# A change to a kernel

A Trainium2 kernel in Tile. Each change is traced through the code before it is run; then its result is given, and at the end why.

## The inputs

From the reference program:

~~~python
D_MODEL = 1024
BATCH = 1
SEQ = 2048
DEPTH = 2
DEC_BATCH = 1
DEC_SEQ = 512
PAST_LEN = 128
HEAD_DIM = 64
N_HEADS = D_MODEL // HEAD_DIM
N_KV_HEADS = N_HEADS // 4
GROUP = N_HEADS // N_KV_HEADS
ATTN_WIDTH = N_HEADS * HEAD_DIM
KV_WIDTH = N_KV_HEADS * HEAD_DIM
ATTN_IN_WIDTH = 2 * ATTN_WIDTH + 2 * KV_WIDTH
WINDOW = 128
BLOCK = 128
NUM_BUCKETS = 32
MAX_DISTANCE = 128
N_FGROUPS = 4
FGROUP_CH = D_MODEL // N_FGROUPS
FOURIER_WIDTH = D_MODEL
RMS_EPS = 1e-6
N_MIXERS = 2
N_ATTN_LAYERS = (DEPTH + 1) // 2
N_FOURIER_LAYERS = DEPTH // 2
kernel_name = "hybrid_window_gqa_fnet_encoder"
_drawn_inputs = setup_inputs
def setup_inputs(seed: int = 0) -> dict:
    key = jax.random.key(seed)
    ks = jax.random.split(key, 12)
    f32 = jnp.float32
    return {
        "x_prompt": jax.random.normal(ks[0], (BATCH, SEQ, D_MODEL), f32),
        "x_sample": jax.random.normal(ks[1], (DEC_BATCH, DEC_SEQ, D_MODEL), f32),
        "rel_bias": 0.5 * jax.random.normal(ks[2], (NUM_BUCKETS, N_HEADS), f32),
        "attn_norm": 1.0 + 0.02 * jax.random.normal(ks[3], (N_ATTN_LAYERS, D_MODEL), f32),
        "attn_w_in": jax.random.normal(ks[4], (N_ATTN_LAYERS, D_MODEL, ATTN_IN_WIDTH), f32) * D_MODEL ** -0.5,
        "attn_w_out": jax.random.normal(ks[5], (N_ATTN_LAYERS, ATTN_WIDTH, D_MODEL), f32) * ATTN_WIDTH ** -0.5,
        "attn_sink": 0.5 * jax.random.normal(ks[6], (N_ATTN_LAYERS, N_HEADS), f32),
        "fourier_norm": 1.0 + 0.02 * jax.random.normal(ks[7], (N_FOURIER_LAYERS, D_MODEL), f32),
        "fourier_w_gate": jax.random.normal(ks[8], (N_FOURIER_LAYERS, D_MODEL, FOURIER_WIDTH), f32) * D_MODEL ** -0.5,
        "fourier_w_out": jax.random.normal(ks[9], (N_FOURIER_LAYERS, FOURIER_WIDTH, D_MODEL), f32) * FOURIER_WIDTH ** -0.5,
        "final_norm": 1.0 + 0.02 * jax.random.normal(ks[10], (D_MODEL,), f32),
    }
def setup_inputs(seed=0):
    import zlib
    import numpy as np
    out = dict(_drawn_inputs(seed))
    spreads = {}
    factors = {'attn_norm': 8.0, 'attn_sink': 8.0, 'fourier_norm': 36.032, 'final_norm': 8.532}
    for name, (base, spread) in spreads.items():
        noise = np.random.default_rng([zlib.crc32(name.encode()), seed]).standard_normal(out[name].shape)
        drawn = base * np.exp(spread * noise) if base else spread * noise
        out[name] = __import__('jax').numpy.asarray(drawn.astype(out[name].dtype))
    for name, factor in factors.items():
        out[name] = (out[name] * factor).astype(out[name].dtype)
    return out
~~~

## The kernel

This version passes the check below. Parts that the changes do not touch are left out, as marked.

~~~python
import math
from collections import namedtuple
from contextlib import ExitStack
import concourse.bass as bass
from concourse import mybir
from concourse.masks import make_identity
from concourse._compat import with_exitstack
F32 = mybir.dt.float32
F32R = mybir.dt.float32r
BF16 = mybir.dt.bfloat16
I32 = mybir.dt.int32
AF = mybir.ActivationFunctionType
ALU = mybir.AluOpType
PSUM = bass.MemoryType.PSUM
ISSUE = mybir.DependencyInfo(mybir.DependencyClass.NoSync, mybir.DependencyReason.DATA)
DRAM = bass.MemoryType.DRAM
P = 128
D = 1024
SEQ = 2048
# ... lines 20 to 27 left out
LINE = 512
LATE = (8, 9)
AGAIN = (0, 10, 11, 12)
CH = 512
CHUNKS = [(2048, SEQ, T), (0, 0, SEQ), (512, 0, SEQ), (1024, 0, SEQ), (1536, 0, SEQ)]
def f32(ap):
    return ap.bitcast(F32)
@with_exitstack
def encoder(
    ctx, tc, x, xT, w_in, w_out, rel_bias, sink, g0, onehot, w_gate, w_fout, g1, gf, chan, tabs, mirror, y_prompt, y_sample
):
    nc = tc.nc
    PE, ACT, DVE, POOL, SP = nc.tensor, nc.scalar, nc.vector, nc.gpsimd, nc.sync
    cpool = ctx.enter_context(tc.tile_pool(name="cpool", bufs=1))
    main = ctx.enter_context(tc.tile_pool(name="main", bufs=1))
    xp = ctx.enter_context(tc.tile_pool(name="xp", bufs=1))
# ... lines 44 to 50 stand in the diff
    POOL.memset(mhalf, -0.5)
    g0s = cpool.tile([P, KD], F32, name="g0s")
    ACT.dma_start(g0s, g0.rearrange("(k p) -> p k", p=P))
    x1d = dram.tile([T, D], F32, name="x1d")
    s2d = [dram.tile([n, D], F32, name=f"s2d{i}") for i, n in enumerate((SEQ, DEC))]
    odd = dram.tile([3, 2, P, D], F32, name="odd")
    gsd = dram.tile([4, P, D], F32, name="gsd")
    wsd = [dram.tile([P, 2, D], F32R, name=f"wsd{i}") for i in range(28)]
    evd = dram.tile([3, 2, P, D], F32, name="evd")
    sumd = [[dram.tile([P, 2, 512], F32, name=f"sumd{r}_{k}") for k in range(4)] for r in range(2)]
    b21d = [dram.tile([P, 2, 512], F32R, name=f"b21d{k}") for k in range(4)]
    fbd = [dram.tile([P, 2, 512], F32R, name=f"fbd{k}") for k in range(KD)]
# ... lines 63 to 69 stand in the diff
        return main.tile(shape, dtype, align_bytes=LINE, tag="hT", bufs=8, name=name)
    def inv_rms(ss, n, name, place=lambda ins: None):
        inv = main.tile([P, 8], F32, tag="inv", bufs=2, name=name)
        place(DVE.tensor_scalar(inv[:, :n], ss[:, :n], 1.0 / D, EPS, ALU.mult, ALU.add))
        POOL.tensor_tensor(inv[:, :n], inv[:, :n], mhalf[:, :n], ALU.pow)
        return inv
    def matmul3(out, a, b, start, stop, more=False):
        for i, j in ((0, 0), (0, 1), (1, 0)):
            pe(PE.matmul(out, a[i], b[j], start=start and i + j == 0, stop=stop and i == 1, skip_group_check=more))
# ... lines 79 to 85 left out
    def load_w(c, n, name, lo_engine=None, late=None, w32=None):
        w = wp.tile([P, 2, D], F32R, align_bytes=LINE, tag="w", bufs=4, name=f"w{name}")
        if c == 1 and n in AGAIN:
            w32 = xtile([P, D], F32, f"w32{name}")
            SP.dma_start(w32, w_in[n])
            ACT.copy(w[:, 0], w32)
            DVE.tensor_tensor(w[:, 1], w32, f32(w[:, 0]), ALU.subtract)
# ... lines 93 to 99 left out
        ACT.copy(w[:, 0], w32)
        if lo_engine is None:
            for i in range(4):
                cs = slice(i * 256, i * 256 + 256)
                POOL.tensor_tensor(w[:, 1, cs], w32[:, cs], f32(w[:, 0, cs]), ALU.subtract)
        else:
            lo_engine.tensor_tensor(w[:, 1], w32, f32(w[:, 0]), ALU.subtract)
# ... lines 107 to 113 left out
    def seq(engine, ins):
        after(ins, chain.get(engine))
        chain[engine] = ins
        return ins
    def pe(ins):
        return seq(PE, ins) if PE in chain else ins
    def attention_phase():
        with ExitStack() as es:
            ap = es.enter_context(tc.tile_pool(name="attn", bufs=1))
            spsum = es.enter_context(tc.tile_pool(name="spsum", bufs=1, space=PSUM))
            stage.append(lambda name: wp.tile([P, D], F32, align_bytes=LINE, tag="uT", bufs=8, name=name))
            stage.append(lambda name: xtile([P, D], F32, name))
            def stats(c):
                tok, lo_t, hi_t = CHUNKS[c]
                nt = min(640, hi_t - tok) // P
                ss = main.tile([P, 8], F32, tag="ss", bufs=2, name=f"ss{c}")
                xs = []
                def one(i):
                    if i:
                        sq = ACT.activation(xs[i - 1], xs[i - 1], AF.Square, accum_out=ss[:, i - 1 : i])
                        if c > 1:
                            seq(ACT, sq)
                        else:
                            after(sq, last_exp[0])
                    if i < nt:
                        xs.append(xtile([P, D], F32, f"xs{c}_{i}"))
                        after(SP.dma_start(xs[i], x[tok + i * P : tok + (i + 1) * P, :]), last_exp[0])
                return [lambda i=i: one(i) for i in range(nt + 1)] + [
                    lambda: inv_rms(ss, nt, f"inv{c}", lambda ins: seq(DVE, ins) if c > 1 else None)
                ]
            def spread(c, inv, place=None):
# ... lines 145 to 150 left out
                for i0 in range(0, nt, 4):
                    m = min(4, nt - i0)
                    ps = bank(f"ib{c}_{i0}") if place is None else place
                    for i in range(m):
                        PE.transpose(ps[:, i * P : (i + 1) * P], inv[:, i0 + i : i0 + i + 1].to_broadcast([P, P]), ident)
                    ACT.copy(invb[:, i0 * P : (i0 + m) * P], ps[:, : m * P])
                return invb
            def make_h(c, invb, between={}):
# ... lines 159 to 161 left out
                for k in range(KD):
                    if invb is None:
                        if k % 2 == 0:
                            xk2 = wp.tile([P, 2, CH], F32, align_bytes=LINE, tag="uT", bufs=8, name=f"xk{c}_{k}")
# ... lines 166 to 172 left out
                    h = main.tile([P, 2, CH], F32R, align_bytes=LINE, tag="hT", bufs=8, name=f"h{c}_{k}")
                    gk = g0s[:, k : k + 1]
                    hi = ACT.activation(h[:, 0, :], xk[:, :CH], AF.Copy, scale=gk)
                    lo = DVE.scalar_tensor_tensor(h[:, 1, :], xk[:, :CH], gk, f32(h[:, 0, :]), ALU.mult, ALU.subtract)
                    after(hi, last_u[0])
                    after(lo, last_u[1])
# ... lines 179 to 181 left out
                    if n > CH:
                        if k % 4 == 0:
                            hl = ap.tile([P, 4, 2, P], F32R, align_bytes=LINE, tag="qab", bufs=2, name=f"hl{c}_{k}")
                        ACT.activation(hl[:, k % 4, 0], xk[:, CH:], AF.Copy, scale=gk)
                        DVE.scalar_tensor_tensor(
                            hl[:, k % 4, 1], xk[:, CH:], gk, f32(hl[:, k % 4, 0]), ALU.mult, ALU.subtract
# ... lines 188 to 192 left out
            ps = bank("idle")
            for i in range(WARM):
                PE.matmul(ps, idle[:, :P], idle, start=True, stop=True)
            last_u = [None, None]
            wk = wp.tile([P, 2, D], F32R, align_bytes=LINE, tag="w", bufs=4, name="wk0_0")
            wk32 = stage[0]("w32k0_0")
            def half(i):
                cs = slice(i * 512, i * 512 + 512)
                (SP, ACT)[i].dma_start(wk32[:, cs], w_in[8, :, cs])
                return lambda: (
                    tc.keep_in_program_order(ACT.copy(wk[:, 0, cs], wk32[:, cs])),
                    DVE.tensor_tensor(wk[:, 1, cs], wk32[:, cs], f32(wk[:, 0, cs]), ALU.subtract),
# ... lines 205 to 209 left out
            def bias_rows():
# ... lines 211 to 216 left out
                bp = bank("bp")
                PE.matmul(bp[:NH], rb, oh, start=True, stop=True)
                brow = ap.tile([NH, 512], F32, tag="tmp", bufs=2, name="brow")
                DVE.tensor_copy(brow, bp[:NH])
                POOL.dma_start(rowd, brow)
                sk = ap.tile([P, NH], F32, tag="sk", name="sk")
                SP.dma_start(sk, bass.AP(sink.tensor, sink.offset, [[0, P], [1, NH]]))
# ... lines 224 to 230 stand in the diff
                    DVE.memset(s[:, cs], 0.0)
            kall = ap.tile([P, 4, 2, 768], F32R, align_bytes=LINE, name="kwin")
            kwin = [kall[:, g] for g in range(4)]
            vblk = {}
            last_exp, last_evac, last_mul, last_lo = [None], [None], [None], [None]
# ... lines 236 to 239 left out
            def kv_proj(c, hs, halo, norms=None, early=None):
# ... lines 241 to 248 left out
                def evac_k(t, ps, n, wc):
                    ps = scaled(ps, invb, f"k{t}")
                    for j in range(2):
                        kw = kwin[2 * t + j]
                        sp = ps[j * 64 : j * 64 + 64, :n]
                        cs = slice(wc, wc + n)
                        for rows in (slice(0, 64), slice(64, 128)):
                            ACT.copy(kw[rows, 0, cs], sp)
                            DVE.tensor_tensor(kw[rows, 1, cs], sp, f32(kw[rows, 0, cs]), ALU.subtract)
                wk = early or [load_w(c, 8 + t, f"k{c}_{t}", DVE) for t in range(2)]
                def wslice(w, k, c0, n):
                    hi, lo = w[k // 4]
                    ks = slice((k % 4) * 256 + c0, (k % 4) * 256 + c0 + n)
                    return hi[:, ks], lo[:, ks]
                def cols(h, c0, n):
                    return h[0][:, c0 : c0 + n], h[1][:, c0 : c0 + n]
                kps = [spt[1 + t][:, :n] for t in range(2)]
                for k in range(KD):
# ... lines 267 to 273 stand in the diff
                    ACT.copy(kh, ps)
                wv = []
                if norms is not None:
                    wv.append(load_w(c, 10, f"v{c}_0", DVE))
                    inv = norms()
                else:
# ... lines 280 to 285 left out
                for i0 in range(0, len(blocks), 4):
                    group = blocks[i0 : i0 + 4]
                    ps = [bank(f"vp{c}_{i0}_{i}")[:, :256] for i in range(len(group))]
                    for k in range(KD):
                        for i, (src, c0, b) in enumerate(group):
                            matmul3(ps[i], cols(src[k], c0, P), wslice(wv, k, 0, 256), k == 0, k == KD - 1)
                        if norms is not None and k == 4:
                            invb = spread(c, inv, spt[0])
                    for i, (src, c0, b) in enumerate(group):
                        v = ap.tile([P, 4, 2, HD], F32R, align_bytes=LINE, tag="v", bufs=6, name=f"v{c}_{b}")
# ... lines 296 to 301 left out
                        DVE.scalar_tensor_tensor(v[:, :, 1, :], vp, sc, f32(v[:, :, 0, :]), ALU.mult, ALU.subtract)
                        vblk[b] = v
                if norms is not None:
                    for t in range(2):
                        evac_k(t, kps[t], n, own0 + P)
                if halo:
                    pt = bank(f"kht{c}")[:, :256]
# ... lines 309 to 315 stand in the diff
                steps = []
                st = {}
                def fetch():
                    for which, n in (("q", p), ("g", 12 + p)):
                        st["w32" + which] = fetch_w(n, f"{which}{c}_{p}")
                def load():
                    for which, n in (("q", p), ("g", 12 + p)):
                        st[which] = load_w(c, n, f"{which}{c}_{p}", None if p else DVE, w32=st.get("w32" + which))
                def mm(which, k):
                    if k == 0:
                        st["ps" + which] = bank(f"{which}p{c}_{p}")
                    ks = slice(k * P, (k + 1) * P)
                    w = st[which]
                    matmul3(st["ps" + which], (w[0][:, ks], w[1][:, ks]), hs[k], k == 0, k == KD - 1)
                def evac_q():
                    ps = scaled(st["psq"], invb, f"q{p}")
                    qab = ap.tile([P, 2, CH], F32R, align_bytes=LINE, tag="qab", bufs=2, name=f"qab{c}_{p}")
                    seq(ACT, ACT.activation(qab[:, 0], ps, AF.Copy, scale=-0.125))
                    lo = DVE.scalar_tensor_tensor(qab[:, 1], ps, -0.125, f32(qab[:, 0]), ALU.mult, ALU.subtract)
                    seq(DVE, lo)
                    res["q"] = qab
                def evac_g():
                    ps = scaled(st["psg"], invb, f"g{p}")
                    th = ap.tile([P, CH], F32, tag="tmp", bufs=2, name=f"th{c}_{p}")
                    seq(ACT, ACT.activation(th, ps, AF.Tanh, scale=0.5))
                    s = ap.tile([P, CH], F32, tag="s", bufs=2, name=f"s{c}_{p}")
                    seq(DVE, DVE.scalar_tensor_tensor(s, th, 1.0, ps, ALU.add, ALU.mult))
                    res["s"] = s
                def one(which, evac, k):
                    mm(which, k)
                    if k == KD - 1:
                        if c == p == 0 and which == "g":
                            late.append(evac)
                        else:
                            evac()
                for which, evac in (("q", evac_q), ("g", evac_g)):
                    steps += [lambda which=which, evac=evac, k=k: one(which, evac, k) for k in range(KD)]
                return fetch, load, steps
            def attention(c, p, res, uTs):
                tok, lo_t, hi_t = CHUNKS[c]
                g = p // 2
                st = {}
                def start(behind=None):
# ... lines 359 to 364 left out
                    st["bias"] = bt
                    uT = wp.tile([P, 2, CH], F32R, align_bytes=LINE, tag="uT", bufs=8, name=f"uT{c}_{p}")
                    uTs.append((uT[:, 0], uT[:, 1]))
                    st["uT"] = uT
                def sinks():
                    ends = ACT.copy(
                        st["bias"][:, :, 0:386:385], sk[:, 2 * p : 2 * p + 2, None].to_broadcast([P, 2, 2])
                    )
                    if p:
                        seq(ACT, ends)
                def span(b):
                    gb = tok // P + b
                    k0 = 1 if tok + b * P == lo_t else 0
                    k1 = 2 if tok + (b + 1) * P == hi_t else 3
                    return gb, k0, k1
                def scores(b, banks):
                    gb, k0, k1 = span(b)
                    for i, (qp, kp) in enumerate(((0, 0), (0, 1), (1, 0))):
                        for j in range(2):
                            rows = slice(64 * j, 64 * j + 64)
                            pe(PE.matmul(
                                banks[j][:, 2 + k0 * P : 2 + k1 * P],
                                res["q"][rows, qp, b * P : (b + 1) * P],
                                kwin[g][rows, kp, b * P + k0 * P : b * P + k1 * P],
                                start=i == 0,
                                stop=i == 2,
                            ))
                    for j in range(2):
                        st["ps", b, j] = banks[j]
                def edges(b):
                    gb, k0, k1 = span(b)
                    return (1 + k0 * P, 386) if k1 == 3 else (0, 1 + k1 * P)
                def biased(b, j):
                    e0, e1 = edges(b)
                    ps = st.pop(("ps", b, j))
                    s = st[b, j] = ap.tile([P, 388], F32, tag="S", bufs=5, name=f"S{c}_{p}_{b}_{j}")
                    seq(DVE, DVE.tensor_tensor_reduce(
                        out=s[:, e0:e1], in0=ps[:, 1 + e0 : 1 + e1], in1=st["bias"][:, j, 386 - e1 : 386 - e0][:, ::-1],
                        scale=1.0, scalar=3.0e38, op0=ALU.add, op1=ALU.min, accum_out=s[:, 386:387],
                    ))
                def exps(b, j):
                    e0, e1 = edges(b)
                    s = st[b, j]
                    last_exp[0] = seq(ACT, ACT.activation(
                        s[:, e0:e1], s[:, e0:e1], AF.Exp, bias=s[:, 386:387], scale=-1.0, accum_out=s[:, 387:388]
                    ))
                def divide(b, j):
                    gb, k0, k1 = span(b)
                    s = st[b, j]
                    ks, den = slice(1 + k0 * P, 1 + k1 * P), s[:, 387:388]
                    seq(DVE, DVE.reciprocal(den, den))
                    if j > b % 2:
                        seq(ACT, ACT.activation(s[:, ks], s[:, ks], AF.Copy, scale=den))
                    elif c:
# ... lines 419 to 445 stand in the diff
                    out = st["av"] = bank(f"av{c}_{p}_{b}")
                    by_b = out.rearrange("p (b c) -> p b c", b=2)
                    todo = [(gb, slice(1, 4, 2), by_b), (gb + 1, slice(2, 5, 2), by_b)]
                    if k0 == 0:
                        todo.append((gb - 1, 0, out[:, :256]))
                    if k1 == 3:
                        todo.append((gb + 2, 5, out[:, 256:]))
                    for n, (kb, at, to) in enumerate(todo):
                        v = vblk[kb][:, g].rearrange("p a d -> p (a d)")
                        for part in range(2):
                            pt = pts[:, part].rearrange("p b k h q -> p (b k) (h q)")[:, at]
                            pe(PE.matmul(
                                to, v, pt, start=n == part == 0, stop=part == 1 and n in (1, len(todo) - 1),
                                skip_group_check=n > 1,
                            ))
                def out_evac(b):
                    ps = st.pop("av").rearrange("p (b h q) -> p b h q", b=2, h=2)
                    t2 = ap.tile([64, 2, 2, P], F32, tag="t2", bufs=1, name=f"t2{c}_{p}_{b}")
                    last_evac[0] = seq(ACT, ACT.copy(t2, ps[64:128]))
                    cs = slice(b * P, (b + 2) * P)
                    uT = st["uT"]
# ... lines 467 to 470 left out
                    for j in range(2):
                        seq(DVE, DVE.tensor_tensor(o[64 * j : 64 * j + 64], ps[0:64, :, j], t2[:, :, j], ALU.add))
                    s, hi, lo = (t.rearrange("p (b q) -> p b q", b=2) for t in (res["s"][:, cs], uT[:, 0, cs], uT[:, 1, cs]))
                    eng.tensor_tensor(o, o, s, ALU.mult)
                    def split():
                        up = seq(ACT, ACT.copy(hi, o))
                        low = eng.tensor_tensor(lo, o, f32(hi), ALU.subtract)
# ... lines 478 to 481 left out
                    return split
                return start, sinks, scores, biased, exps, divide, transp, parts, av, out_evac
            def out_proj(c, uTs):
                tok = CHUNKS[c][0]
                steps = []
# ... lines 487 to 493 stand in the diff
                    ws = slice((k % 2) * 512, (k % 2) * 512 + 512)
                    for i in tiles:
                        cs = slice(i * P, (i + 1) * P)
                        a = (uTs[k][0][:, cs], uTs[k][1][:, cs])
                        matmul3(st["ps"][i], a, (hi[:, ws], lo[:, ws]), k == 0, k == KD - 1)
# ... lines 499 to 508 left out
                def places():
                    t = ap.tile([P, 6, 512], F32, align_bytes=LINE, tag="pt", bufs=1, name=f"xrl{c}")
                    spare = [t[:, i] for i in range(6)]
                    for at in [(0, i) for i in range(4)] + [(1, i) for i in range(4)]:
                        ahead[at] = residual(*at, None if at < (0, 3) else spare.pop(0))
                def evac(half):
                    if inner and half == 0:
                        places()
                    for i in range(4):
                        if inner:
                            xt = ahead[half, i]
                        else:
                            xt = residual(half, i, res_tile.pop(0) if res_tile and i == 3 else None)
                        DVE.tensor_tensor(xt, xt, st["ps"][i], ALU.add)
# ... lines 523 to 532 left out
            Heads = namedtuple("Heads", "start sinks scores biased exps divide transp parts av out_evac")
            def pieces(out, a, b, op):
                for i in range(2):
                    cs = slice(i * 256, i * 256 + 256)
                    after(POOL.tensor_tensor(out[:, cs], a[:, cs], b[:, cs], op), last_lo[0])
            def gate_sums(k):
                rows = []
                def load():
                    for r in (2 * k, 2 * k + 1):
                        t = xtile([P, 2, 512], F32, f"w32g{r}")
                        src = w_gate[:, r // 2, :, (r % 2) * 512 : (r % 2) * 512 + 512]
                        after(SP.dma_start(t, src.rearrange("h p c -> p h c")), last_exp[0])
                        rows.append(t)
                def lower():
                    b21 = rows[1][:, 0]
                    t = xtile([P, 2, 512], F32R, f"wB21_{k}")
                    seq(ACT, ACT.copy(t[:, 0], b21))
                    pieces(t[:, 1], b21, f32(t[:, 0]), ALU.subtract)
                    stores.append((f32(b21d[k]), f32(t)))
                def sums():
                    (b11, b12), (b21, b22) = ((t[:, 0], t[:, 1]) for t in rows)
                    pieces(b22, b22, b12, ALU.subtract)
                    pieces(b12, b12, b11, ALU.subtract)
                def more():
                    (b11, b12), (b21, b22) = ((t[:, 0], t[:, 1]) for t in rows)
                    pieces(b11, b11, b22, ALU.add)
                    pieces(b21, b21, b11, ALU.subtract)
                    stores.extend((sumd[r][k], rows[r]) for r in range(2))
                return [load, lower, sums, more]
            def out_sums(k):
                rows = []
                def load():
                    for r in (k, k + 4):
                        t = xtile([P, 2, 512], F32, f"w32e{r}")
                        src = w_fout[:, r // 2, :, (r % 2) * 512 : (r % 2) * 512 + 512]
                        after(SP.dma_start(t, src.rearrange("h p c -> p h c")), last_exp[0])
                        rows.append(t)
                def sums(two):
                    (b11, b12), (b21, b22) = ((t[:, 0], t[:, 1]) for t in rows)
                    if two:
                        pieces(b11, b11, b22, ALU.add)
                        pieces(b21, b21, b11, ALU.subtract)
                    else:
                        pieces(b22, b22, b12, ALU.subtract)
                        pieces(b12, b12, b11, ALU.subtract)
                def split(dst, row, half):
                    src = rows[row][:, half]
                    t = xtile([P, 2, 512], F32R, f"e{k}_{row}{half}")
                    seq(ACT, ACT.copy(t[:, 0], src))
                    pieces(t[:, 1], src, f32(t[:, 0]), ALU.subtract)
# ... lines 583 to 587 left out
            def store():
                while stores:
                    after(SP.dma_start(*stores.pop(0)), last_exp[0])
# ... lines 591 to 593 left out
            EXTRA = {c: dict(zip(AT, gate_sums(c - 1) + out_sums(c - 1))) for c in range(1, 5)}
            for steps in EXTRA.values():
                steps.update({i: store for i in (7, 12, 22, 30, 37)})
            def quarters(place, k):
                t = ready["B", k] = place([P, 2, 512], F32, f"w32B_{k}")
                for half, r in enumerate((2 * k, 2 * k + 1)):
                    after(SP.dma_start(t[:, half], w_gate[half, r // 2, :, (r % 2) * 512 : (r % 2) * 512 + 512]), last_exp[0])
            def ahead():
# ... lines 602 to 604 left out
                def even_odd():
                    t = ready["chan"] = xtile([P, 2, 2, 256], F32R, "chan_sb")
                    src = ready["table"].rearrange("p (a n o) -> p o a n", a=2, o=2)
                    for kk in range(2):
                        for odd in range(2):
                            seq(ACT, ACT.activation(
                                t[:, kk, :, odd * P : (odd + 1) * P], src[:, odd], AF.Copy, scale=-1.0 if kk and odd else 1.0
                            ))
                def rows(i):
# ... lines 614 to 623 left out
                mine = [last, lambda: rows(1), lambda: rows(0), lambda: sums(0), lambda: sums(1), lambda: sums(2),
                        lambda: sums(3), lambda: quarters(htile, 3)]
                steps = dict(zip((42, 45, 48, 52, 56), quarter + [transform, even_odd]))
                steps.update(zip(range(57, 65), mine))
# ... lines 628 to 635 left out
            for c in range(len(CHUNKS)):
# ... lines 637 to 660 left out
                chain.pop(PE, None)
# ... lines 662 to 672 left out
                def extra(i):
                    nonlocal norm_steps, invb, inv
                    if c + 1 < len(CHUNKS):
                        if i == 24:
                            norm_steps = stats(c + 1)
                        if i >= (38 if c else 24) and i % (2 if c else 4) == 0 and norm_steps:
                            inv = norm_steps.pop(0)()
                        elif i == 56:
                            invb = spread(c + 1, inv)
                    if c in EXTRA and i in EXTRA[c]:
                        EXTRA[c][i]()
                    if c == len(CHUNKS) - 1 and i in AHEAD:
# ... lines 685 to 692 stand in the diff
                    behind = None
                    if c == 0 and n in (8, 10):
                        fetches[n // 2 + 2]()
                        behind = last_fetch[0]
                    if n % 2 == 0 and n < 14:
                        at[n // 2 + 1].start(behind)
                    if n % 2 and n // 2 + 2 < 8:
                        loads[n // 2 + 2]()
                    chain.setdefault(PE, None)
# ... lines 702 to 719 stand in the diff
                    if split and c:
                        split()
                        split = None
                    if new:
                        if n < 15:
                            for j in range(2):
                                new[0].biased(new[1] + 1, j)
                        while late:
                            late.pop()()
                        new[0].divide(new[1], 0)
                        for j in range(2):
                            new[0].exps(new[1] + 1, j)
                        new[0].divide(new[1], 1)
                        for j in range(2):
                            new[0].divide(new[1] + 1, j)
                    for i in range(quota[2 * n] if n < 15 else 18 - n):
                        (work or op).pop(0)()
# ... lines 737 to 739 left out
                    if old:
                        old[0].av(old[1])
                        split = old[0].out_evac(old[1])
# ... lines 743 to 749 left out
                    for i in range(half):
                        (work or op).pop(0)()
                chain.pop(PE)
                if c == len(CHUNKS) - 1:
                    for i in range(2):
                        op[i]()
                        op[i] = lambda: None
                tail = op
            return tail
# ... lines 759 to 765 stand in the diff
                return fp.tile(shape, dtype, align_bytes=LINE, tag="L", bufs=20, name=name)
            def right(shape, dtype, name):
                return zp.tile(shape, dtype, align_bytes=LINE, tag="R", bufs=16, name=name)
            ch = ready["chan"]
            def zt(name):
                return right([P, D], F32, name)
            def split(t, src, lo_engine=DVE):
                ACT.copy(t[:, 0], src)
                for cs in (slice(0, 256), slice(256, 512)) if lo_engine is POOL else (slice(0, 512),):
                    lo_engine.tensor_tensor(t[:, 1, cs], src[:, cs], f32(t[:, 0, cs]), ALU.subtract)
                return t[:, 0], t[:, 1]
            def split_T(src, name, flip=False):
                out = []
                for hf in range(2):
                    ps = bank(f"tr{name}_{hf}")
                    for k in range(4):
                        c0 = (hf * 4 + k) * P
                        PE.transpose(ps[:, k * P : (k + 1) * P], src[:, c0 : c0 + P], ident)
                    t = main.tile([P, 2, 512], F32R, align_bytes=LINE, tag="hT", bufs=8, name=f"tT{name}_{hf}")
# ... lines 785 to 787 left out
                    hi, lo = (t[:, i].rearrange("p (k q) -> p k q", k=4) for i in range(2))
                    ACT.copy(hi, src4)
                    DVE.tensor_tensor(lo, src4, f32(hi), ALU.subtract)
# ... lines 791 to 793 left out
            def sumsq(src, name):
                ss = main.tile([P, 8], F32, tag="ss", bufs=2, name=f"ss{name}")
                junk = fp.tile([P, 512], F32, tag="c12", bufs=1, name=f"jk{name}").bitcast(BF16)
                ACT.activation(junk, src, AF.Square, accum_out=ss[:, 0:1])
                return inv_rms(ss, 1, f"inv{name}")
            class Pair:
# ... lines 800 to 806 left out
                def norms(self, i):
                    xt = self.x[i]
                    inv = sumsq(xt, f"b{self.ts[i]}")
                    DVE.scalar_tensor_tensor(xt, xt, inv[:, 0:1], gb, ALU.mult, ALU.mult)
                def turn(self, i, hf):
                    name = f"b{self.ts[i]}_{hf}"
                    ps = bank(f"tr{name}")
                    for k in range(4):
                        c0 = (k * 2 + hf) * P
                        PE.transpose(ps[:, k * P : (k + 1) * P], self.x[i][:, c0 : c0 + P], ident)
                    self.ps[i, hf] = ps
                    if (i, hf) != (1, 0):
                        self.A[i, hf] = self.own(ps, name)
                def own(self, src, name):
                    t = htile([P, 2, 512], F32R, f"tT{name}")
                    ACT.copy(t[:, 0], src)
                    DVE.tensor_tensor(t[:, 1], src, f32(t[:, 0]), ALU.subtract)
                    return t[:, 0], t[:, 1]
                def odd(self):
                    ps = self.ps[1, 1]
                    DVE.scalar_tensor_tensor(ps, ps, -2.0, self.F[1], ALU.mult, ALU.add)
                    self.diff = self.own(ps, f"d{self.n}")
                def sums(self, i):
# ... lines 830 to 833 left out
                    if i % 2:
                        ACT.copy(out, ps[1, 0])
                    a, b, op = {
                        1: lambda: (out, ps[1, 1], ALU.add),
                        2: lambda: (F[1], ps[0, 0], ALU.subtract),
                        3: lambda: (ps[0, 0], out, ALU.subtract),
                        4: lambda: (ps[0, 1], F[2], ALU.subtract),
                    }[i]()
                    DVE.tensor_tensor(out, a, b, op)
                def parts(self, i):
                    self.S[i] = split(left([P, 2, 512], F32R, f"S{i}_{self.n}"), self.F[i])
                def z(self, hf):
# ... lines 846 to 848 left out
                    ps = bank(f"z{t}_{hf}")
                    for gg in range(2):
                        gs = slice((hf * 2 + gg) * P, (hf * 2 + gg + 1) * P)
# ... lines 852 to 861 left out
                def z_odd_even(self):
                    t = self.ts[1]
                    self.zs[1] = zt(f"z{t}")
                    for g in range(4):
                        ps = bank(f"z{t}_{g}")
                        for odd, m in enumerate((self.S[1], self.diff)):
                            to = ps[:, odd * 256 : odd * 256 + 256].rearrange("p (a n) -> p a n", a=2)
                            for part in range(2):
                                PE.matmul(
# ... lines 871 to 878 left out
            def prod(out, a, b, ks, first):
                for k in ks:
                    cs = slice(k * P, (k + 1) * P)
                    matmul3(out, (a[0][:, cs], a[1][:, cs]), b[k], first and k == 0, k == 3, not first)
            b21 = []
            def more():
                k = len(b21)
                if k < 4 * len(pairs):
                    t = right([P, 2, 512], F32R, f"b21_{k}")
                    SP.dma_start(f32(t), f32(b21d[k % 4]))
                    b21.append((t[:, 0], t[:, 1]))
            def gates(pr, hooks):
                n, A, S = pr.n, pr.A, pr.S
                W = psum2.tile([P, 512], F32, tag="acc", name=f"W{n}")
                Z = psum2.tile([P, 512], F32, tag="acc", name=f"Z{n}")
                X = psum2.tile([P, 512], F32, tag="acc", name=f"X{n}")
# ... lines 895 to 911 left out
                ACT.copy(c11, W)
# ... lines 913 to 918 left out
                ACT.copy(c22, Z)
# ... lines 920 to 922 left out
                ACT.copy(c12, W)
# ... lines 924 to 946 left out
            def take(w32, k, place, *names):
                for w, half in sorted(zip(names, range(2))):
                    wg[w][k] = split(place([P, 2, 512], F32R, f"w{w}_{k}"), w32[:, half], POOL if w == "N4" else DVE)
            def build(k):
                w32 = right([P, 2, 512], F32, f"w32N_{k}")
                for half in range(2):
                    SP.dma_start(w32[:, half], sumd[1][k][:, half])
                take(w32, k, right, "N4", "T3")
            def tt(out, a, b, op):
                DVE.tensor_tensor(out, a, b, op)
            def radix4(z, name):
                e = zt(f"e{name}")
                tt(e, z[0], z[2], ALU.add)
                tt(z[0], z[0], z[2], ALU.subtract)
                tt(z[2], z[1], z[3], ALU.add)
                tt(z[1], z[1], z[3], ALU.subtract)
                tt(z[3], e, z[2], ALU.subtract)
# ... lines 964 to 968 left out
            pairs = [Pair(2 * gi + i // 2, tiles[i : i + 2]) for gi, tiles in enumerate(order) for i in (0, 2)]
# ... lines 970 to 973 left out
            ACT.dma_start(gb, bass.AP(g1.tensor, g1.offset, [[0, P], [1, D]]))
            split_steps = [("T", k) for k in range(4)] + [("B", k) for k in (3, 0, 1, 2)]
            for i, s in enumerate(tail):
# ... lines 977 to 979 left out
                if i in (4, 5):
                    second((4, 5).index(i) ^ 1)
                if i in (8, 10):
                    pairs[1].norms((8, 10).index(i) ^ 1)
                if 1 <= i < 9:
# ... lines 985 to 990 stand in the diff
                pr.turn(1, 1)
                pr.sums(1)
                pr.odd()
            def turns2(pr):
                pr.turn(0, 0)
                pr.sums(2)
                pr.parts(1)
                pr.turn(0, 1)
                pr.sums(4)
                pr.parts(2)
            def turns3(pr):
                pr.parts(4)
            def turns4(pr):
                pr.sums(3)
                pr.parts(3)
# ... lines 1006 to 1024 left out
            pr.parts(1)
            pr.parts(2)
# ... lines 1027 to 1033 left out
            for n, pr in enumerate(pairs[:-1]):
# ... lines 1035 to 1044 left out
            gfb = fp.tile([P, D], F32, tag="gb", bufs=1, name="gfb")
            SP.dma_start(gfb, bass.AP(gf.tensor, gf.offset, [[0, P], [1, D]]))
            def rows(ap, r):
# ... lines 1048 to 1052 left out
            def gated(name, r, place):
                s2 = place([P, D], F32, f"s2{name}_{r[0]}")
                src, off = (s2d[0], 0) if r[0] < SEQ else (s2d[1], SEQ)
                if r[2] is None:
                    SP.dma_start(s2, rows(src, (r[0] - off, r[1])))
                else:
                    at = bass.IndirectOffsetOnAxis(ap=mir[:, r[2] : r[2] + 1], axis=0)
                    POOL.indirect_dma_start(s2, None, src, at)
# ... lines 1061 to 1063 left out
            def halves_of(name, gr, gs, hf):
                out = []
                for i, g in enumerate((gr, gs)):
                    if g is not None:
                        t = main.tile([P, 2, 512], F32R, align_bytes=LINE, tag="hT", bufs=8, name=f"g{name}_{hf}_{i}")
                        gv = g[:, hf * 512 : hf * 512 + 512]
                        ACT.copy(t[:, 0], gv)
                        DVE.tensor_tensor(t[:, 1], gv, f32(t[:, 0]), ALU.subtract)
                        out.append(t)
                return out
            def position(name, tab, gr, gs, tiles, loads=None, parts=None, between=None):
                s2s, tb = loads or position_loads(name, tab, tiles)
                cs, sn, ns = [(tb[:, 2 * i], tb[:, 2 * i + 1]) for i in range(3)]
                bp = bank(f"B{name}")
                us = [zt(f"u{name}_{i}") for i in range(len(tiles))]
                for hf in range(2):
                    ts = parts[hf] if parts else halves_of(name, gr, gs, hf)
                    if hf and between:
                        between()
                    def acc(out, tabs, c0, n):
                        for i, (w, t) in enumerate(zip(tabs, ts)):
# ... lines 1085 to 1089 left out
                    a = bank(f"A{name}_{hf}")[:, :260].rearrange("p (g c) -> p g c", g=2)
# ... lines 1091 to 1094 left out
                    ACT.copy(uv[0][:, :, 0 : P + 1], a[:, :, 0 : P + 1])
                    re, im = uv[0][:, :, 1:P], b[:, :, 1:P]
                    for v in uv[1:]:
                        ACT.copy(v[:, :, 0 : P + 1 : P], a[:, :, 0 : P + 1 : P])
# ... lines 1099 to 1126 left out
            class Outs:
# ... lines 1128 to 1139 left out
                def own(self, i, hf):
                    t = htile([P, 2, 512], F32R, f"tT{self.n}_{i}{hf}")
                    hi, lo = (t[:, j].rearrange("p (k q) -> p k q", k=4) for j in range(2))
# ... lines 1143 to 1173 left out
                def products(self, hooks, last=False):
# ... lines 1175 to 1198 left out
                    if last:
                        ss = main.tile([P, 8], F32, tag="ss", bufs=2, name="ssl")
# ... lines 1201 to 1228 left out
            def step(*positions):
                new = [t for p in positions for t in position(*p)]
                if pend:
                    finish(*pend.pop(0))
                new = [(split_T(u, f"u{r[0]}", r[2] is not None), r) for u, r in new]
# ... lines 1234 to 1258 left out
            def f_split(k):
                for kk in range(2):
                    t = left([P, 2, 512], F32R, f"wo{2 * k + kk}")
                    src = w32f[k][:, kk]
# ... lines 1263 to 1268 left out
            one = sample(1, (2, 3), (xtile, xtile), (xtile, left), htile)
# ... lines 1270 to 1278 left out
            new = position(*early[0])
# ... lines 1280 to 1287 left out
            new = [(split_T(u, f"u{r[0]}", r[2] is not None), r) for u, r in new]
# ... lines 1289 to 1392 left out
    half, exact = 16, 8
# ... lines 1394 to 1396 left out
def constants():
# ... lines 1398 to 1403 left out
    def parts(a):
        m, e = np.frexp(a)
        hi = np.ldexp(np.round(m * 4096.0) / 4096.0, e)
        return hi.astype(np.float32), (a - hi).astype(np.float32)
# ... lines 1408 to 1414 left out
    for k1 in range(9):
# ... lines 1416 to 1463 left out
~~~

## The check

Each version is built for the chip and then run in the instruction-level simulator with its race detector on. The run must end, and the outputs must be finite and agree with the reference within bounds. A version can fail by a data race, a semaphore race, a deadlock, NaN or inf, wrong values, a read of memory that it has not written, or a refusal by the build. The simulator fills memory that was never written with NaN and refuses most reads of bytes that still belong to an earlier tile. Tile gives a tile its slot at its first write; tiles of one tag take their slots in the order in which the code first writes them, while other ready work may be reordered; a deadlock over slots is found when the kernel is built. The race detector takes semaphore waits and drains, with what follows from them, as order. Queue order serves between TensorE's matmuls and transposes, except in the row-tile case below; on another engine it does not order a compute instruction's write after an earlier compute instruction's read, whatever the distance. It also counts as data races, when nothing orders them, two engines on one PSUM bank and 32-partition quadrant, reads included; two matmuls from different row tiles of one tiling mode into one bank and quadrant; and two Pool instructions in which different Q7 cores both read or both write the same 16 partitions, the cores being counted from each operand's start partition. A wait on an engine's compute instruction covers its earlier compute instructions. Most reads of SBUF or PSUM bytes last written under another tensor's name are refused, padding included.

## Change 1, to the kernel above

~~~diff
--- before.py
+++ after.py
@@ -44,7 +44,8 @@
     wstack = ctx.enter_context(ExitStack())
     wp = wstack.enter_context(tc.tile_pool(name="wp", bufs=1, side="right"))
     dram = ctx.enter_context(tc.tile_pool(name="dram", bufs=1, space=DRAM))
-    psum = ctx.enter_context(tc.tile_pool(name="psum", bufs=5, space=PSUM))
+    pstack = ctx.enter_context(ExitStack())
+    banks = [pstack.enter_context(tc.tile_pool(name="psum", bufs=4, space=PSUM))]
     ident = cpool.tile([P, P], F32, name="ident")
     make_identity(nc, ident)
     mhalf = cpool.tile([P, 8], F32, name="mhalf")
@@ -63,7 +64,7 @@
     ftd = {w: [dram.tile([P, 2, 512], F32R, name=f"f{w}d{k}") for k in range(4)] for w in ("T1", "T2", "T3", "N4")}
     god = {k1: [dram.tile([P, D], F32, name=f"god{k1}_{i}") for i in range(2)] for k1 in (7, 3, 5)}
     def bank(name):
-        return psum.tile([P, 512], F32, tag="bank", name=name)
+        return banks[-1].tile([P, 512], F32, tag="bank", name=name)
     def xtile(shape, dtype, name):
         return xp.tile(shape, dtype, align_bytes=LINE, tag="x", bufs=4, name=name)
     def htile(shape, dtype, name):
@@ -224,7 +225,7 @@
                 DVE.tensor_scalar(sk, sk, -1.0, None, ALU.mult)
                 return rowd, sk
             spt = []
-            for i in range(3):
+            for i in range(4):
                 spt.append(spsum.tile([P, 512], F32, name=f"spt{i}"))
             def zeros(s):
                 for cs in (slice(0, 2), slice(386, 388)):
@@ -267,7 +268,7 @@
                     for t in range(2):
                         matmul3(kps[t], wslice(wk, k, t * P, P), cols(hs[k], own0, n), k == 0, k == KD - 1)
                 if halo:
-                    ps = bank(f"kh{c}")[:, :256]
+                    ps = spt[3][:, :256]
                     for k in range(KD):
                         matmul3(ps, halo[k], wslice(wk, k, 0, 256), k == 0, k == KD - 1)
                     kh = ap.tile([P, 256], F32, tag="tmp", bufs=2, name=f"kh{c}")
@@ -309,7 +310,7 @@
                     for t in range(2):
                         PE.transpose(pt[:, t * P : t * P + P], kh[:, t * P : t * P + P], ident)
                         evac_k(t, pt[:, t * P : t * P + P], P, CH + P)
-                for t in range(3):
+                for t in range(4):
                     zeros(spt[t])
                 return invb
             def qg_proj(c, p, hs, res, invb=None):
@@ -419,27 +420,37 @@
                         seq(DVE, DVE.tensor_scalar(s[:, ks], s[:, ks], den, None, ALU.mult))
                     else:
                         seq(DVE, DVE.tensor_scalar(s[:, ks], s[:, ks], den, None, ALU.mult, ALU.add, accum_out=s[:, 386:387]))
+                def units(b):
+                    k0, k1 = span(b)[1], span(b + 1)[2]
+                    return 2 * k0, 6 + 2 * k1
                 def transp(b):
-                    gb, k0, k1 = span(b)
-                    ss = [st.pop((b, j)) for j in range(2)]
-                    if b % 2 == 0:
-                        st["pts"] = ap.tile([P, 2, 2, 3, 2, P], F32R, align_bytes=LINE, tag="pt", bufs=1, name=f"pts{c}_{p}_{b}")
-                    ps = st["pt", b] = [
-                        bank(f"pt{c}_{p}_{b}_{h}")[:, :384].rearrange("p (k j q) -> p k j q", k=3, j=2) for h in range(2)
-                    ]
-                    for j in range(2):
-                        for kb in range(k0, k1):
-                            for h in range(2):
-                                rows = slice(64 * h, 64 * h + 64)
-                                pe(PE.transpose(
-                                    ps[h][:, kb, j, :], ss[j][rows, 1 + kb * P : 1 + (kb + 1) * P], ident[rows, rows]
-                                ))
+                    u0, u1 = units(b)
+                    ss = {(i, j): st.pop((b + i, j)) for i in range(2) for j in range(2)}
+                    st["pts"] = ap.tile([P, 2, 2, 3, 2, P], F32R, align_bytes=LINE, tag="pt", bufs=1, name=f"pts{c}_{p}_{b}")
+                    ps = st["pt"] = [bank(f"pt{c}_{p}_{b}_{h}") for h in range(3)]
+                    def one(u, h):
+                        i, kb, j = u // 6, u // 2 % 3, u % 2
+                        rows = slice(64 * h, 64 * h + 64)
+                        n = u - u0
+                        out = ps[h][:, n * 64 : n * 64 + 64] if n < 8 else ps[2][:, (n - 8) * P + 64 * h : (n - 8) * P + 64 * h + 64]
+                        pe(PE.transpose(out, ss[i, j][rows, 1 + kb * P : 1 + (kb + 1) * P], ident[rows, rows]))
+                    upper = list(range(u0, u1))
+                    for a, z in zip(upper, upper[8:] + upper[:8]):
+                        one(a, 0)
+                        one(z, 1)
                 def parts(b):
-                    gb, k0, k1 = span(b)
-                    for h, ps in enumerate(st.pop(("pt", b))):
-                        hi, lo = (st["pts"][:, i, b % 2, k0:k1, :, 64 * h : 64 * h + 64] for i in range(2))
-                        seq(ACT, ACT.copy(hi, ps[:, k0:k1]))
-                        seq(DVE, DVE.tensor_tensor(lo, ps[:, k0:k1], f32(hi), ALU.subtract))
+                    u0, u1 = units(b)
+                    ps = st.pop("pt")
+                    flat = st["pts"].rearrange("p a b k j q -> p a (b k j) q")
+                    for h in range(3):
+                        if h < 2:
+                            src = ps[h].rearrange("p (u q) -> p u q", u=8)
+                            hi, lo = (flat[:, i, u0 : u0 + 8, 64 * h : 64 * h + 64] for i in range(2))
+                        else:
+                            src = ps[2][:, : (u1 - u0 - 8) * P].rearrange("p (u q) -> p u q", q=P)
+                            hi, lo = (flat[:, i, u0 + 8 : u1] for i in range(2))
+                        seq(ACT, ACT.copy(hi, src))
+                        seq(DVE, DVE.tensor_tensor(lo, src, f32(hi), ALU.subtract))
                 def av(b):
                     gb, k0, k1 = span(b)[0], span(b)[1], span(b + 1)[2]
                     pts = st.pop("pts")
@@ -487,7 +498,8 @@
                 st = {}
                 def mm(half, k, tiles):
                     if k == 0 and 3 in tiles:
-                        st["ps"] = (spt if half == 0 else []) + [bank(f"op{c}_{half}_{i}") for i in range(3 * (1 - half), 4)]
+                        own = [bank(f"op{c}_{half}_{i}") for i in range(3 * half or 1)]
+                        st["ps"] = own + spt[3:] if half else spt[:3] + own
                     if k % 2 == 0 and 3 in tiles:
                         st["w", k // 2] = load_w(c, 20 + half * 4 + k // 2, f"o{c}_{half}_{k}")
                     hi, lo = st["w", k // 2]
@@ -685,8 +697,6 @@
                         AHEAD[i]()
                     if c == 0 and i % 8 == 3 and 1 <= i // 8 < 3:
                         load_w(0, LATE[i // 8 - 1], f"late{i // 8}", late=last_exp[0])
-                fourth = bank(f"s{c}")
-                zeros(fourth)
                 for n in range(17):
                     new = (at[n // 2], 2 * (n % 2)) if n < 16 else None
                     old = (at[(n - 1) // 2], 2 * ((n - 1) % 2)) if n else None
@@ -702,18 +712,16 @@
                     if new:
                         new[0].scores(new[1], spt[:2])
                     if old:
-                        for b in range(2):
-                            old[0].transp(old[1] + b)
+                        old[0].transp(old[1])
                     if new:
                         for j in range(2):
                             new[0].biased(new[1], j)
-                        new[0].scores(new[1] + 1, (spt[2], spt[0] if n else fourth))
+                        new[0].scores(new[1] + 1, spt[2:])
                     if n == 15:
                         for j in range(2):
                             new[0].biased(new[1] + 1, j)
                     if old:
-                        for b in range(2):
-                            old[0].parts(old[1] + b)
+                        old[0].parts(old[1])
                     if new:
                         for j in range(2):
                             new[0].exps(new[1], j)
@@ -759,7 +767,7 @@
     def fourier_phase(tail):
         with ExitStack() as es:
             fp = es.enter_context(tc.tile_pool(name="four", bufs=1, reuse_waits="tile"))
-            psum2 = es.enter_context(tc.tile_pool(name="psum2", bufs=3, space=PSUM, reuse_waits="tile"))
+            psum2 = es.enter_context(tc.tile_pool(name="psum2", bufs=3, space=PSUM, side="right", reuse_waits="tile"))
             gb = fp.tile([P, D], F32, tag="gb", bufs=1, name="g1b")
             mir = fp.tile([P, 8], I32, name="mir")
             def left(shape, dtype, name):
@@ -985,6 +993,8 @@
                     w, k = split_steps[i - 1]
                     take(ready[w, k], k, left, *{"T": ("T2", "T1"), "B": ("B11", "B22")}[w])
             wstack.close()
+            pstack.close()
+            banks.append(es.enter_context(tc.tile_pool(name="psum3", bufs=5, space=PSUM, reuse_waits="tile")))
             zp = es.enter_context(tc.tile_pool(name="zp", bufs=1, side="right", reuse_waits="tile"))
             def turns1(pr):
                 pr.turn(1, 0)
~~~

### Trace

1. The hunks, in order.
- Pool "psum": `bufs=5` becomes 4, held in `pstack`; `bank()` takes from `banks[-1]`, tag "bank".
- `spt`: four tiles in `spsum` instead of three.
- Halo K product: `bank(kh)` becomes `spt[3][:, :256]`.
- `zeros` runs on four `spt` tiles.
- `units`, `transp`, `parts`: one call per block pair, three banks instead of four, new layout and new order.
- `out_proj`: half 0 uses `spt[:3]` plus one bank; half 1 uses three banks plus `spt[3]`.
- `fourth` and its `zeros` are removed; the second `scores` goes to `spt[2:]`.
- `psum2` gets `side="right"`; after `wstack.close()`, `pstack.close()` and a new pool `psum3` with `bufs=5`.

2. Bank count. Attention: 4 + 4 = 8 banks, as 5 + 3 before. During the tail: "psum" 4 + `psum2` 3 = 7. After `pstack.close()`: `psum2` 3 + `psum3` 5 = 8. `spsum` closes with `attention_phase`'s `es`. Does a tail step touch `spt` after that close? For the last chunk `op[0]`, `op[1]` run inside the phase. The construction of `steps` in `out_proj` (499 to 508, 523 to 532) is left out. In `mm`, half 1 now takes `own + spt[3:]`, where the old code took `range(0, 4)` banks for half 1 and `spt` only for half 0. This needs care, in step 6.

3. `transp`, index check. Middle pair: k0 = 0, k1 = 3, so u0 = 0, u1 = 12. At a sequence start, k0 = 1 gives u0 = 2, u1 = 12. At an end, k1 = 2 gives u1 = 10. Unit u = 6i + 2kb + j matches `flat`'s "(b k j)". For i = 0 the upper limit k1 = 3 holds, because block b (0 or 2) is never the last. For i = 1, k0 = 0 holds. Units n < 8 go to `ps[h]` columns 64n to 64n+63, which fill 512 columns. Units n ≥ 8 go to `ps[2]` at (n−8)·128 + 64h, up to 512 for n = 11. `parts` reads `ps[h]` as 8 × 64 into `flat[:, i, u0:u0+8, 64h:64h+64]`, and `ps[2]` as (u1−u0−8) × 128. Every column read is written by a transpose. The values land correctly.

4. `transp`, row tiles. `rows = slice(64*h, 64*h+64)` makes h = 0 and h = 1 two different row tiles (SBUF start partitions 0 and 64). Each output spans 128 partitions, so all four quadrants. In the old code `ps[h]` was one tile per h, so within one `transp` call no bank saw both row tiles. Now the order for u0 = 0 is zip(0..11, [8,9,10,11,0..7]):
- `one(0,0)` to ps0, `one(8,1)` to ps2 columns 64–127;
- pairs 2 to 4: h = 0 units 1–3 to ps0, h = 1 units 9–11 to ps2;
- pairs 5 to 8: h = 0 units 4–7 to ps0, h = 1 units 0–3 to ps1;
- pairs 9 to 12: h = 0 units 8–11 to ps2 columns 0–63 and onward, h = 1 units 4–7 to ps1.

So bank `ps[2]` receives writes from row tile 64 (pairs 1–4) and later from row tile 0 (pairs 9–12), in the same quadrants. Is anything ordering `one(11,1)` before `one(8,0)`? `pe()` calls `seq`, which calls `after`; its body is left out, and the only printed dependency kind is `ISSUE`, class `NoSync`. The two write disjoint columns of one tile on one engine. The Trainium skill, "PSUM — Partial Sum Buffer", states that different row tiles may not access one bank at the same time and that software must synchronise them. The check counts this pair as a data race and does not take queue order across row tiles, so the eight transposes between them give no order.

5. Could a semaphore order them indirectly? `one(8,0)` reads `ss[1,0]` rows 0–63. Its waits are on the `divide` writers of S (ACT/DVE) and on the release of the `ps[2]` slot. All of these precede `one(8,1)`, the first write of `ps[2]`, and none follows a PE instruction of this `transp` call. `one(8,1)` already waited on S(b+1, 0), so `one(8,0)` needs no newer wait. In between, `one(0,1)` first writes `ps[1]` and waits for that slot's release. With 4 slots, that slot belongs to an earlier tile (a q/g projection bank or `av` of the previous n), released by ACT/DVE reads. Those reads follow PE instructions issued before this `transp`, so they do not cover `one(11,1)`. No wait on PE's own semaphore comes from the printed lines. First occurrence: c = 0, n = 1, b = 0. CHUNKS[0] has tok = lo_t = 2048, so u0 = 2 and ten units remain. Pairs 1–2 write units 10, 11 with h = 1 into `ps[2]`. Pairs 9–10 write units 10, 11 with h = 0 into `ps[2]`. The pair is present on the very first call and on every later one.

6. `out_proj` half 1 on `spt[3]`. If half 1 of the last chunk runs in the tail, `spt[3]` is written after `spsum` closed, while `psum2` is open. That would be a use of a tile whose pool has closed, and perhaps a build refusal. The step order is in left-out lines. The printed comprehension `range(3 * half or 1)` gives one bank for half 0 and three for half 1, with no ambiguity. For c < 4, `zeros` at the end of the next `kv_proj` restores columns 0–1 and 386–387 after these writes. `spt[3][:, :256]` for the halo overwrites columns 0–1 before that same `zeros`. The last chunk's case cannot be settled from the printed lines, because the argument `half` may be mapped in those lines.

7. Slots with `bufs=4`. `transp` first writes ps0, ps2, ps1 and holds three slots until `parts`. A projection bank can stay open across n, which makes four. `av` then needs a slot that `parts` frees, and `parts` stands earlier in program order. For c = p = 0 the g bank waits for the `late` evacuation, which is popped inside n = 0 before any `transp`. `kv_proj` uses four `vp` banks with `spread` placed in `spt[0]`. `kht` follows the V evacuations. `spread(c+1)` at i = 56 takes a bank only briefly. Before, 5 slots served 4 transpose banks; now 4 serve 3, so the margin of one slot is kept. No cycle shows.

8. `scores` into `spt[2:]`: j = 0 goes to spt2 and j = 1 to spt3, one row tile per bank. `biased` reads columns 1 and 386, which `zeros` covers for all four tiles. The removed `fourth` took only its own memset waits with it.

9. Weighing. The row-tile pair on `ps[2]` is present on every schedule, from c = 0, n = 1, and no printed line gives it a semaphore. A build refusal from `spt[3]` in the tail or from the pool closing order would come earlier, but it rests on unseen lines. The forecast is a data race in the bank `pt..._2`.

Verdict before the run: it fails with a data race (chance of passing: 14 in 100).

### Result

The version failed with a data race.

~~~text
PsumBankConflict: PSUM bank conflict (core 0): PE WRITE(pt0_0_0_2_647) and the earlier PE WRITE(pt0_0_0_2_647) both use PSUM bank 1, partitions 0-31, and nothing orders them: the earlier instruction is PE instruction #264 and engine PE is only synchronized with PE instructions through #233. PSUM collision: two Tensor Engine matmuls from different row tiles (stationary operands at SBUF partitions 64 and 0, tiling mode 64x128) write the same PSUM bank quadrant (partitions 0-127 and 0-127) without ordering. The PE array runs different row tiles of one tiling mode concurrently; on trn2 this is NRT error 1004 (PSUM_COLLISION) at 4 or more fp32 columns per matmul and silently wrong sums at 1-2 columns.
Prior Instruction I-651 :  PE Matmult wait:S[DVE_49]>=61 out=[dt.float32@pt0_0_0_2_647_set+192:[[512, 128], [1, 64]]] in=[dt.float32@ident_72_set+8256:[[128, 64], [1, 64]], dt.float32@S0_0_1_1_581_set+25089:[[388, 64], [1, 128]]] start_tensor_calc=True stop_tensor_calc=True is_transpose=True tile_size=(64, 128) tile_position=(64, 0) 
Current Instruction I-664 :  PE Matmult out=[dt.float32@pt0_0_0_2_647_set:[[512, 128], [1, 64]]] in=[dt.float32@ident_72_set:[[128, 64], [1, 64]], dt.float32@S0_0_1_0_579_set+257:[[388, 64], [1, 128]]] start_tensor_calc=True stop_tensor_calc=True is_transpose=True tile_size=(64, 128) tile_position=(0, 0) 
~~~

## Trying a fix

Steps 4 and 5 found this fault. I-651 is `one(11, 1)`, tile position (64, 0), columns 192 to 255. I-664 is `one(10, 0)`, position (0, 0), column 0. Both write `pt0_0_0_2`, unordered. The third bank must see one row tile only; 128-row transposes supply that.

~~~diff
--- before.py
+++ after.py
@@ -429,14 +429,12 @@
                     st["pts"] = ap.tile([P, 2, 2, 3, 2, P], F32R, align_bytes=LINE, tag="pt", bufs=1, name=f"pts{c}_{p}_{b}")
                     ps = st["pt"] = [bank(f"pt{c}_{p}_{b}_{h}") for h in range(3)]
-                    def one(u, h):
+                    def one(u, out, rows):
                         i, kb, j = u // 6, u // 2 % 3, u % 2
-                        rows = slice(64 * h, 64 * h + 64)
-                        n = u - u0
-                        out = ps[h][:, n * 64 : n * 64 + 64] if n < 8 else ps[2][:, (n - 8) * P + 64 * h : (n - 8) * P + 64 * h + 64]
                         pe(PE.transpose(out, ss[i, j][rows, 1 + kb * P : 1 + (kb + 1) * P], ident[rows, rows]))
-                    upper = list(range(u0, u1))
-                    for a, z in zip(upper, upper[8:] + upper[:8]):
-                        one(a, 0)
-                        one(z, 1)
+                    for n in range(8):
+                        for h in range(2):
+                            one(u0 + n, ps[h][:, n * 64 : n * 64 + 64], slice(64 * h, 64 * h + 64))
+                    for n in range(u1 - u0 - 8):
+                        one(u0 + 8 + n, ps[2][:, n * P : (n + 1) * P], slice(0, P))
                 def parts(b):
                     u0, u1 = units(b)
~~~

`ps[0]` now sees only rows 0 to 63, `ps[1]` only rows 64 to 127, and `ps[2]` only full 128-row transposes, so no bank mixes row tiles. Each full transpose fills the same 128 columns as the two halves did, so `parts` is unchanged and three banks still suffice. First writes now go `ps[0]`, `ps[1]`, `ps[2]`. The build already accepted four slots; a hidden fault around `spt[3]` in the tail or the pool change remains the main risk. Chance of passing: 80 in 100.

The patched version passed the check.

The run confirms that the patched version passes the check, tail included; it was not run on a chip. The patch cures the fault: `ps[2]` takes writes with 128-row operands only, and no wait is added. It keeps the three banks per block pair and gives up the pairing of two row tiles for the units from n = 8 on. The printed lines show no other bank to mend.

## Why change 1 failed

The rule stands in the message and in the Trainium skill, "PSUM — Partial Sum Buffer": different row tiles of one tiling mode must not write one bank and quadrant without software synchronisation; disjoint columns did not help here. The kernel before the change also alternated h, but each h had its own tile `ps[h]`. On a chip such a pair, if it overlaps, raises error 1004 at 64 columns; whether writes twelve transposes apart overlap is not run.

The trace in hindsight. Step 4 decided it, and step 5 named the first call and the units that the message reports. Step 4's "eight transposes between them" is right for the case that it lists, u0 = 0 with u1 = 12, where pairs 5 to 8 lie between. The reported call has u0 = 2: pairs 3 to 8 lie between, which makes twelve. Step 4 rested on the left-out body of `after`; the message's statement that nothing orders the two writes settles it. Step 6 rested on left-out lines. The build accepted the kernel, which closes step 7's slot doubt and the build refusal that step 6 feared. The patched version leaves `spt[3]` and the pools as the change set them and passes, so the check finds no fault in the tail either; whether a tail step uses `spt[3]` cannot be read from the printed lines.

To carry over. When a change packs transposes or matmuls into fewer PSUM banks, list for each bank the SBUF start partitions and row counts of its writers. Writes from two row tiles of one tiling mode into one bank and quadrant need separate tiles, operands on one row tile instead (the 128-row ones here), or an order other than the queue's, from semaphore waits, what follows from them, or a drain. Neither their distance in the queue nor disjoint columns replace that order.
